# FFN hidden-activation transpose moved from VectorE block transposes to TensorE transposes into the up-projection PSUM banks, with the head/rest split, Strassen-style sums and semaphore counts reworked per token tile

A Trainium2 kernel in raw Bass, reviewed for correctness before it was run.

## The reference

~~~python
import math
import jax, jax.numpy as jnp
from jax import lax
import numpy as np
D_MODEL = 2048
BATCH = 1
SEQ = 256
DEPTH = 2
N_MIXERS = 2
HEAD_DIM = 64
N_HEADS = D_MODEL // HEAD_DIM
SWA_KV_HEADS = 8
SWA_GROUP = N_HEADS // SWA_KV_HEADS
WINDOW = 128
BLOCK = 128
ROPE_THETA = 500000.0
ROT_DIM = HEAD_DIM // 4
D_FF = int(math.ceil((8 * D_MODEL / 3) / 256) * 256)
N_SWA = (DEPTH + 1) // 2
N_FOX = DEPTH // 2
RMS_EPS = 1e-6
kernel_name = "hybrid_swa_sink_fox_swiglu_sandwich"
def rmsnorm(x, g):
    x32 = x.astype(jnp.float32)
    y = x32 * lax.rsqrt(jnp.mean(x32 * x32, axis=-1, keepdims=True) + RMS_EPS) * g.astype(jnp.float32)
    return y.astype(x.dtype)
def rotary_tables(positions, dtype):
    inv_freq = ROPE_THETA ** (-jnp.arange(0, ROT_DIM, 2, dtype=jnp.float32) / ROT_DIM)
    ang = positions.astype(jnp.float32)[..., None] * inv_freq
    return jnp.cos(ang)[:, :, None, :].astype(dtype), jnp.sin(ang)[:, :, None, :].astype(dtype)
def partial_rotary(x, cos, sin):
    xr, xp = x[..., :ROT_DIM], x[..., ROT_DIM:]
    x1, x2 = xr[..., :ROT_DIM // 2], xr[..., ROT_DIM // 2:]
    rot = jnp.concatenate([x1 * cos - x2 * sin, x2 * cos + x1 * sin], axis=-1)
    return jnp.concatenate([rot, xp], axis=-1)
def swa_sink_attention(h, w_in, sinks, w_out, cos, sin):
    B, S, _ = h.shape
    nblk = S // BLOCK
    qkv = h @ w_in
    qd, kd = N_HEADS * HEAD_DIM, SWA_KV_HEADS * HEAD_DIM
    q = qkv[..., :qd].reshape(B, S, N_HEADS, HEAD_DIM)
    k = qkv[..., qd:qd + kd].reshape(B, S, SWA_KV_HEADS, HEAD_DIM)
    v = qkv[..., qd + kd:].reshape(B, S, SWA_KV_HEADS, HEAD_DIM)
    q = partial_rotary(q, cos, sin)
    k = partial_rotary(k, cos, sin)
    qb = q.reshape(B, nblk, BLOCK, SWA_KV_HEADS, SWA_GROUP, HEAD_DIM)
    def band(t):
        tb = t.reshape(B, nblk, BLOCK, SWA_KV_HEADS, HEAD_DIM)
        prev = jnp.pad(tb[:, :-1], ((0, 0), (1, 0), (0, 0), (0, 0), (0, 0)))
        return jnp.concatenate([prev, tb], axis=2)
    kband, vband = band(k), band(v)
    scale = HEAD_DIM ** -0.5
    s = jnp.einsum('bnqkgd,bnskd->bnkgqs', qb, kband).astype(jnp.float32) * scale
    q_loc = jnp.arange(BLOCK)[:, None]
    s_loc = jnp.arange(2 * BLOCK)[None, :]
    rel = BLOCK + q_loc - s_loc
    in_win = (rel >= 0) & (rel < WINDOW)
    has_prev = (jnp.arange(nblk) > 0)[:, None, None] | (s_loc >= BLOCK)[None]
    valid = (in_win[None] & has_prev)[None, :, None, None]
    s = jnp.where(valid, s, -jnp.inf)
    sink = sinks.astype(jnp.float32).reshape(SWA_KV_HEADS, SWA_GROUP)[None, None, :, :, None, None]
    m = jnp.maximum(jnp.max(s, axis=-1, keepdims=True), sink)
    p = jnp.exp(s - m)
    denom = jnp.sum(p, axis=-1, keepdims=True) + jnp.exp(sink - m)
    probs = (p / denom).astype(v.dtype)
    out = jnp.einsum('bnkgqs,bnskd->bnqkgd', probs, vband).reshape(B, S, N_HEADS * HEAD_DIM)
    return out @ w_out
def forgetting_attention(h, w_in, b_f, w_out):
    B, S, _ = h.shape
    nblk = S // BLOCK
    hd = N_HEADS * HEAD_DIM
    proj = h @ w_in
    q = proj[..., :hd].reshape(B, S, N_HEADS, HEAD_DIM)
    k = proj[..., hd:2 * hd].reshape(B, S, N_HEADS, HEAD_DIM)
    v = proj[..., 2 * hd:3 * hd].reshape(B, S, N_HEADS, HEAD_DIM)
    f_logit = proj[..., 3 * hd:]
    log_f = jax.nn.log_sigmoid(f_logit.astype(jnp.float32) + b_f.astype(jnp.float32))
    c = jnp.transpose(jnp.cumsum(log_f, axis=1), (0, 2, 1))
    key_pos = jnp.arange(S)
    scale = HEAD_DIM ** -0.5
    def block(i):
        start = i * BLOCK
        qi = lax.dynamic_slice_in_dim(q, start, BLOCK, axis=1)
        ci = lax.dynamic_slice_in_dim(c, start, BLOCK, axis=2)
        s = jnp.einsum('bqhd,bshd->bhqs', qi, k).astype(jnp.float32) * scale
        s = s + ci[..., :, None] - c[:, :, None, :]
        t_pos = start + jnp.arange(BLOCK)
        s = jnp.where(key_pos[None, :] <= t_pos[:, None], s, -jnp.inf)
        p = jax.nn.softmax(s, axis=-1).astype(v.dtype)
        return jnp.einsum('bhqs,bshd->bqhd', p, v)
    out = lax.map(block, jnp.arange(nblk))
    out = jnp.transpose(out, (1, 0, 2, 3, 4)).reshape(B, S, hd)
    return out @ w_out
def swiglu_ffn(h, w_gate_up, w_down):
    gu = h @ w_gate_up
    gate, up = gu[..., :D_FF], gu[..., D_FF:]
    return (jax.nn.silu(gate) * up) @ w_down
def setup_inputs(seed: int = 0) -> dict:
    key = jax.random.key(seed)
    ks = jax.random.split(key, 10)
    f32 = jnp.float32
    x = jax.random.normal(ks[0], (BATCH, SEQ, D_MODEL), f32)
    positions = jnp.broadcast_to(jnp.arange(SEQ, dtype=jnp.int32), (BATCH, SEQ)).astype(jnp.int32)
    norm_gains = 1.0 + 0.05 * jax.random.normal(ks[1], (DEPTH, 4, D_MODEL), f32)
    swa_in_dim = (N_HEADS + 2 * SWA_KV_HEADS) * HEAD_DIM
    swa_w_in = jax.random.normal(ks[2], (N_SWA, D_MODEL, swa_in_dim), f32) * D_MODEL ** -0.5
    swa_sinks = 0.5 * jax.random.normal(ks[3], (N_SWA, N_HEADS), f32)
    swa_w_out = jax.random.normal(ks[4], (N_SWA, N_HEADS * HEAD_DIM, D_MODEL), f32) * (N_HEADS * HEAD_DIM) ** -0.5
    fox_in_dim = 3 * N_HEADS * HEAD_DIM + N_HEADS
    fox_w_in = jax.random.normal(ks[5], (N_FOX, D_MODEL, fox_in_dim), f32) * D_MODEL ** -0.5
    fox_b_f = 2.0 + 0.5 * jax.random.normal(ks[6], (N_FOX, N_HEADS), f32)
    fox_w_out = jax.random.normal(ks[7], (N_FOX, N_HEADS * HEAD_DIM, D_MODEL), f32) * (N_HEADS * HEAD_DIM) ** -0.5
    ffn_w_gate_up = jax.random.normal(ks[8], (DEPTH, D_MODEL, 2 * D_FF), f32) * D_MODEL ** -0.5
    ffn_w_down = jax.random.normal(ks[9], (DEPTH, D_FF, D_MODEL), f32) * D_FF ** -0.5
    return {"x": x, "positions": positions, "norm_gains": norm_gains,
            "swa_w_in": swa_w_in, "swa_sinks": swa_sinks, "swa_w_out": swa_w_out,
            "fox_w_in": fox_w_in, "fox_b_f": fox_b_f, "fox_w_out": fox_w_out,
            "ffn_w_gate_up": ffn_w_gate_up, "ffn_w_down": ffn_w_down}
def reference(x, positions, norm_gains, swa_w_in, swa_sinks, swa_w_out,
              fox_w_in, fox_b_f, fox_w_out, ffn_w_gate_up, ffn_w_down):
    cos, sin = rotary_tables(positions, x.dtype)
    for i in range(DEPTH):
        g = norm_gains[i]
        h = rmsnorm(x, g[0])
        if i % N_MIXERS == 0:
            j = i // N_MIXERS
            y = swa_sink_attention(h, swa_w_in[j], swa_sinks[j], swa_w_out[j], cos, sin)
        else:
            j = i // N_MIXERS
            y = forgetting_attention(h, fox_w_in[j], fox_b_f[j], fox_w_out[j])
        x = x + rmsnorm(y, g[1])
        h = rmsnorm(x, g[2])
        y = swiglu_ffn(h, ffn_w_gate_up[i], ffn_w_down[i])
        x = x + rmsnorm(y, g[3])
    return x
_drawn_inputs = setup_inputs
def setup_inputs(seed=0):
    import zlib
    import numpy as np
    out = dict(_drawn_inputs(seed))
    spreads = {}
    factors = {}
    for name, (base, spread) in spreads.items():
        noise = np.random.default_rng([zlib.crc32(name.encode()), seed]).standard_normal(out[name].shape)
        drawn = base * np.exp(spread * noise) if base else spread * noise
        out[name] = __import__('jax').numpy.asarray(drawn.astype(out[name].dtype))
    for name, factor in factors.items():
        out[name] = (out[name] * factor).astype(out[name].dtype)
    return out
~~~

## The kernel before

This version passed the check below.

Parts that the change does not touch are left out, as marked.

~~~python
from contextlib import ExitStack
import concourse.bass as bass
import numpy as np
from concourse import mybir
from concourse.alu_op_type import AluOpType as ALU
F32 = mybir.dt.float32
F32R = mybir.dt.float32r
I32 = mybir.dt.int32
ACT = mybir.ActivationFunctionType
AX = mybir.AxisListType
P = 128
D = 2048
SEQ = 256
NT = SEQ // P
KT = D // P
CH = 512
NC_D = D // CH
DH = 64
NH = D // DH
GH = CH // DH
NG = NH // GH
KV = 8
D_FF = 5632
FG = D_FF // CH
ROT = DH // 4
HALF = ROT // 2
EPS = 1e-6
SCALE = DH ** -0.5
THETA = 500000.0
NEG = -1.0e30
LOWEST = -3.0e38
ON_PE = 1
UT = 16
STEPS = NT * UT
RING = 24
STAGE = 8
PAIR = 2
NSTAGE = STAGE // PAIR
LOOP_UNITS = 3
FFN_LOOP_UNITS = 4
FFN_UNITS = 2 * FG + 1
SWA_UNITS = 2 + NG
FOX_UNITS = 3 * NG
U_SWA = 0
U_SWA_OUT = U_SWA + SWA_UNITS
U_FFN = [U_SWA_OUT + NC_D, 0]
U_FOX = U_FFN[0] + FFN_UNITS
U_FOX_OUT = U_FOX + FOX_UNITS
U_FFN[1] = U_FOX_OUT + NC_D
U_END = U_FFN[1] + FFN_UNITS
NPROD = 7
GW = FG - 1
NP_LAYER = 2 * GW
B11, B21, B22, T1, T2, T3, T4 = range(NPROD)
PRODUCTS = (B11, B21, T1, T2, B22, T3, T4)
BUFFER = {B11: 0, T1: 0, T2: 0, T4: 0, B22: 1, T3: 1, B21: 2}
ADDED = {T1: (0, 1), T3: (0, 1), T2: (1, 1), T4: (1, 0)}
PRODUCT_STEPS = ({18: 0, 20: 1, 22: 2, 24: 3, 26: 4, 29: 5}, {8: 0, 11: 1, 14: 2, 17: 3, 20: 4, 24: 5})
LAST_PRODUCT, LAST_ADDED = 3, 5
ADD_STEPS = ({20: 0, 22: 1, 24: 2, 26: 3, 28: 4, 31: 5}, {10: 0, 13: 1, 16: 2, 19: 3, 22: 4, 26: 5})
PAIR_HI = ({5: (0, T1), 20: (0, T2), 22: (0, T3), 28: (0, T4), 24: (1, B11), 26: (1, B21), 31: (1, B22)},
           {5: (0, T1), 13: (0, T2), 14: (0, T3), 22: (0, T4), 16: (1, B11), 19: (1, B21), 26: (1, B22)})
HIDDEN_SPLIT = 9
S_HI_STEPS = {12: 0, 14: 1}
TURNED_STEPS = {2: 0, 4: 1, 6: 2, 8: 3}
LOADS_AT = (3, 3)
STD = dict(scores={8: (0, 1), 22: (2, 3)},
           maxima={8: (0, 1), 10: (2, 3), 22: (4, 5), 24: (6, 7)},
           exps={9: 0, 10: 1, 12: 2, 13: 3, 23: 4, 24: 5, 26: 6, 27: 7},
           scaled={11: 0, 15: 1, 25: 2, 29: 3},
           stored={12: 0, 16: 1, 28: 2, 32: 3}, loaded={20: 0, 24: 1, 40: 2, 44: 3},
           pv={42: (0, 1), 60: (2, 3)}, out={43: 0, 61: 1})
LAST = dict(scores={8: (0, 1), 24: (2,), 31: (3,)},
# ... lines 74 to 78 left out
FOX = dict(scores={14: (0, 1), 34: (2, 3)},
# ... lines 80 to 83 left out
FOX_LAST = dict(scores={18: (0, 1), 38: (2,), 50: (3,)},
# ... lines 85 to 88 left out
QK_ATTENDED = 22
HP = GH // 2
X0_STEPS = {1: (22, 24, 26, 28), 2: (25, 27, 29, 31), 3: (22, 24, 26, 28)}
X0_REST_STEPS = {1: (24, 26, 28, 30), 2: (27, 29, 31, 32), 3: (24, 26, 28, 30)}
Y_GAIN_STEPS = {2: (23, 28, 30), 4: (23, 27)}
X_STEPS = {1: (8, 11, 14, 18), 2: (11, 13, 15, 19), 3: (8, 11, 14, 18)}
X_REST_STEPS = {1: (10, 13, 16, 20), 2: (8, 12, 15, 20), 3: (10, 13, 16, 20)}
FG_STEPS = dict(split=34, gate=42, copy=44, turn=46, z=48, exp=50, log=52, cumulate=56, read=57)
HIDDEN_TURNED = {(1, 17): (0, 0), (1, 19): (0, 1)}
HIDDEN_HI = {(1, 25): 0, (2, 5): 1}
HIDDEN_LO_LAST = {(1, 23): 0, (2, 9): 1}
Q = 32
KEYS_TURNED = (1, 4, 7, 13)
QUERIES_TURNED = (18, 22)
EARLY_O = {20: (0, 0), 22: (1, 0), 24: (2, 0), 28: (0, 1), 30: (1, 1)}
EARLY_O_FOX = {17: (0, 0), 18: (1, 0), 19: (2, 0), 20: (3, 0), 22: (4, 0), 24: (5, 0), 28: (0, 1), 30: (1, 1)}
LATE_O = {0: [(2, 1)], 3: [(3, 0), (3, 1)], 14: [(4, 0), (4, 1)], 31: [(5, 0), (5, 1)],
          44: [(6, 0), (6, 1)], 66: [(7, 0), (7, 1)]}
LATE_O_FOX = {0: [(2, 1)], 2: [(3, 1)], 4: [(4, 1)], 6: [(5, 1)], 34: [(6, 0), (6, 1)], 56: [(7, 0), (7, 1)]}
OUT_LAST = tuple((c, t, 12, 16) for c in range(3) for t in range(2))
OUT_PHASES = ((0, 0, 0, 6), (0, 1, 0, 6), (0, 0, 6, 8), (0, 1, 6, 8), (1, 0, 0, 8), (1, 1, 0, 8),
              (0, 0, 8, 10), (0, 1, 8, 10), (1, 0, 8, 10), (1, 1, 8, 10), (2, 0, 0, 10), (2, 1, 0, 10),
              (0, 0, 10, 12), (0, 1, 10, 12), (1, 0, 10, 12), (1, 1, 10, 12), (2, 0, 10, 12), (2, 1, 10, 12)) + OUT_LAST
OUT_PHASES_FOX = ((0, 0, 0, 10), (0, 1, 0, 10), (0, 0, 10, 12), (0, 1, 10, 12),
                  (1, 0, 0, 12), (1, 1, 0, 12), (2, 0, 0, 12), (2, 1, 0, 12)) + OUT_LAST
OUT_STEPS = [[(c, t, j) for c, t, first, end in phases for j in range(first, end)] for phases in (OUT_PHASES, OUT_PHASES_FOX)]
OUT_TILES = [[(c, j) for c, t, j in steps if t == 0] for steps in OUT_STEPS]
INTERLEAVED = 3
OUT_READ = {77: (0, 0), 81: (0, 1), 85: (1, 0), 89: (1, 1), 93: (2, 0), 97: (2, 1)}
OUT_GAIN = {84: (0, 0), 88: (1, 0), 92: (0, 1), 98: (1, 1), 102: (0, 2), 106: (1, 2)}
def ffn_index(u):
# ... lines 120 to 122 left out
    return None
def pair_unit(u):
    f = ffn_index(u)
    return f is not None and 2 <= f[1] < 2 * FG
def pair_number(u):
    layer, n = ffn_index(u)
    return NP_LAYER * layer + n - 2
# ... lines 130 to 197 left out
PLACE, BEFORE = ring_places()
# ... lines 199 to 209 left out
MADE = made_order()
# ... lines 211 to 222 left out
TR = transposes_in_order()
TR_LOOP = TR[("qk", U_FOX + 7, 1)] - TR[("qk", U_FOX + 4, 1)]
def build(nc, x, positions, norm_gains, swa_w_in, swa_sinks, swa_w_out,
          fox_w_in, fox_b_f, fox_w_out, ffn_w_gate_up, ffn_w_down, out):
    with ExitStack() as ctx:
        def sb(name, shape, dt=F32):
            return ctx.enter_context(nc.sbuf_tensor(name, shape, dt))
        def sem(name):
            return ctx.enter_context(nc.semaphore(name))
# ... lines 232 to 261 left out
        KB = 1024
# ... lines 263 to 279 left out
        h_hi = at("h_hi", 0, [P, 4, SEQ], F32R)
        h_lo = at("h_lo", 4 * KB, [P, 4, SEQ], F32R)
        h_sb = at("h_sb", 8 * KB, [P, NT, CH])
        h_t = at("h_t", 12 * KB, [P, 4, SEQ])
        diag = at("diag", 40 * KB, [P, P])
        s_hi = at("s_hi", 44 * KB, [P, 4, 2, P], F32R)
        s_lo = at("s_lo", 48 * KB, [P, 4, 2, P], F32R)
        s_sb = at("s_sb", 8 * KB, [P, 4, 2, P])
        x_base = x_sb.manual_sbuf_range[0] if x_sb.manual_sbuf_range else nc.lookup_mloc(x_sb).addr
        down_w = [[nc.alloc_sbuf_tensor_at(f"down_w{n}", [P, 2, CH], F32, offset=x_base + 4 * KB * n) for n in range(3)],
                  [nc.alloc_sbuf_tensor_at("down_w3", [P, 2, CH], F32, offset=x_base + 12 * KB)]
                  + [at(f"down_w{n}", (16 + 4 * n) * KB, [P, 2, CH]) for n in (4, 5)]]
        ssq_end = at("ssq_end", 41 * KB, [P, NC_D + 1])
        fg_raw = at("fg_raw", 0, [P, KT, NH])
        fg_hl = at("fg_hl", 2 * KB, [P, KT, 2, NH], F32R)
        fg_hi, fg_lo = fg_hl[:, :, 0], fg_hl[:, :, 1]
        tri = at("tri", 6 * KB, [P, P])
# ... lines 297 to 302 left out
        bank = [ctx.enter_context(nc.psum_tensor(f"bank{b}", [P, CH], F32)) for b in range(8)]
# ... lines 304 to 328 left out
        y_gained, x_new = sem("y_gained"), sem("x_new")
        x_sum = sem("x_sum")
        x_saved, x_back = sem("x_saved"), sem("x_back")
        down_loaded = [[sem(f"down_loaded{n}{r}") for r in range(3)] for n in range(2)]
        sum_made = {T1: sem("t1_made"), T2: sem("t2_made"), T3: sem("t3_made"), T4: sem("t4_made")}
        pair_hi, pair_lo = sem("pair_hi"), sem("pair_lo")
        h_turned = sem("h_turned")
        s_made, s_hi_made, s_lo_made = sem("s_made"), sem("s_hi_made"), sem("s_lo_made")
        pair_done, pair_added = sem("pair_done"), sem("pair_added")
        x_squared, pre_mean, pre_rstd = sem("x_squared"), sem("pre_mean"), sem("pre_rstd")
        xt_done, xt_hi, xt_lo = sem("xt_done"), sem("xt_hi"), sem("xt_lo")
        fg_loaded, fg_hi_made, fg_lo_made, fg_done = sem("fg_loaded"), sem("fg_hi_made"), sem("fg_lo_made"), sem("fg_done")
        zt_read, z_done, z_summed = sem("zt_read"), sem("z_done"), sem("z_summed")
# ... lines 342 to 350 left out
        x_dram = nc.dram_tensor("x_scratch", (SEQ, D), F32, kind="Internal").ap().rearrange("(t p) n -> p t n", p=P)
        cum_dram = nc.dram_tensor("cum_scratch", (NH, SEQ), F32, kind="Internal").ap()
        p_dram = [nc.dram_tensor(f"p_scratch{m}", (P, 6 * P), F32, kind="Internal").ap() for m in range(HP)]
        first_dram = [nc.dram_tensor(f"first_scratch{m}", (P, 6 * P), F32, kind="Internal").ap() for m in range(HP)]
# ... lines 355 to 395 left out
        def wait_stg_turned(eng, u, i, t):
# ... lines 397 to 403 left out
            else:
                eng.wait_ge(qk_turned, 2 * c + part + 2 * i)
        def tok(t):
            return slice(t * P, (t + 1) * P)
        def col(n):
# ... lines 409 to 414 left out
        def whole_program(loop, unit):
# ... lines 416 to 428 left out
            straight(U_END - 2, U_END)
        def ffn_part(u):
            f = ffn_index(u)
            if f is None:
# ... lines 433 to 446 left out
        def groups(u, s):
            for v, at_step in ((u - 3, s + 3 * STEPS), (u - 2, s + 2 * STEPS), (u - 1, s + STEPS), (u, s)):
                G = attended(v)
# ... lines 450 to 498 left out
        def hidden_transposed(g, t):
            if turned_on_pe(g, t):
                return xt_ps[t][:, :].rearrange("p (k m) -> p k m", k=4)
            return h_t[:, :, tok(t)]
        def wait_transposed(eng, layer, g, i, t):
            if turned_on_pe(g, t):
                eng.wait_ge(ht_last, layer + 1)
            else:
                eng.wait_ge(ht_done, layer + 1)
        def hidden_split(layer, g, t):
            return layer * (GW + 2) + g + 1 + (t if g == GW else 0)
        def wait_swept(eng, u, i, t, n=0):
            ffn = ffn_part(u)
            n_out = out_chunk(u)
            if t == 1 and n_out is not None and n_out < INTERLEAVED:
                eng.wait_ge(tile_used, UT * (u - n_out) + 40 + 4 * n_out)
            elif t == 1:
                eng.wait_ge(tile_used, UT * u + (4 * (n + 1) if ffn and ffn[2] == 2 else UT) + per_loop(u) * i)
            elif ffn is None:
                eng.wait_ge(proj_done, mixer_unit(u) + 1 + LOOP_UNITS * i)
            elif ffn[2] < 2:
                eng.wait_ge((gate_done, up_done)[ffn[2]], ffn[0] * FG + ffn[1] + 1 + 2 * i)
            else:
                eng.wait_ge(down_done, NC_D * ffn[0] + n + 1)
        def x_part(b, t, q):
            k = NT * q + t if b == 0 else NC_D * t + q
# ... lines 525 to 528 left out
        ENDS = {U_FFN[0] - 1: 1, U_FOX - 1: 2, U_FFN[1] - 1: 3, U_END - 1: 4}
        block = ctx.enter_context(nc.Block())
        @block.sync
        def _(sp):
            def load_x(t, q):
                sp.dma_start(x_sb[:, t, col(q)], x[0, tok(t), col(q)]).then_inc(x_loaded[2 * q + t], 16)
            def store_probabilities(G, m):
                sp.wait_ge(first_turned, HP * G + m + 1)
# ... lines 537 to 567 left out
            def unit(u, i):
                for pr in range(UT // PAIR):
# ... lines 570 to 579 left out
                    if U_SWA_OUT <= u < U_FFN[0]:
                        for a, rows in enumerate(weights(u, i, pr)):
                            sp.dma_start(to[DH * a:DH * (a + 1)], rows).then_inc(raw_loaded[slot], 16)
                    else:
                        sp.dma_start(to, weights(u, i, pr)).then_inc(raw_loaded[slot], 16)
                    if u == 0 and pr == 1:
                        load_x(1, 0)
# ... lines 587 to 589 left out
            for t in range(NT):
                for q in range(NC_D):
                    if (t, q) == (1, ON_PE):
                        continue
                    if (t, q) == (1, NC_D - 1):
                        for h in range(2):
                            sp.wait_ge(x_new, 8 * 3 + 4 * t + q + h)
                            sp.dma_start(out[0, tok(t), half(h)], x_sb[:, t, half(h)]).then_inc(stored, 16)
                        continue
                    sp.wait_ge(x_new, 8 * 3 + 4 * t + q + (0 if t and q > ON_PE else 1))
                    sp.dma_start(out[0, tok(t), col(q)], x_sb[:, t, col(q)]).then_inc(stored, 16)
            sp.wait_ge(stored, 16 * NT * NC_D)
            sp.wait_ge(pe_stored, 16)
        @block.scalar
        def _(act):
            act.dma_start(gains_in[:, :], norm_gains.rearrange("l g (k p) -> (l g k) p", p=P)).then_inc(gains_loaded, 16)
            def round_tile(u, i, j):
# ... lines 607 to 613 left out
                if row is None:
                    nc.scalar.activation(ring_hi[:, PLACE[u, j], :], src, ACT.Identity).then_inc(hi_ready, 1)
                else:
                    nc.scalar.activation(ring_hi[:, PLACE[u, j], :], src, ACT.Identity,
                                         scale=g_t[:, row * KT + j:row * KT + j + 1]).then_inc(hi_ready, 1)
            def round_pair(u, i, k):
                q = pair_number(u)
                p = NPROD * q + k
                if k in ADDED:
                    act.wait_ge(sum_made[k], 16 * (q + 1) + 64 * i)
                else:
                    act.wait_ge(down_loaded[q % 2][BUFFER[k]], 16 * (q // 2 + 1) + 32 * i)
                wait_place(act, ("pair", p), i, u)
                nc.scalar.activation(ring_hi[:, PLACE["pair", p]:PLACE["pair", p] + 2, :], down_w[q % 2][BUFFER[k]][:, :, :], ACT.Identity).then_inc(pair_hi, 1)
            def hidden_heads(u, i):
                q = pair_number(u)
                layer, g, _ = ffn_part(u)
                act.wait_ge(h_turned, q // 2 + 1 + 2 * i)
                if q > 0:
                    act.wait_ge(pair_done, NPROD * q + 4 * NPROD * i)
                nc.scalar.activation(h_hi[:, :, :], h_t[:, :, :], ACT.Identity).then_inc(ht_hi, 1)
            def sum_heads(u, i, half):
                act.wait_ge(s_made, 2 * pair_number(u) + 3 + half + 8 * i)
                nc.scalar.activation(s_hi[:, 2 * half:2 * half + 2], s_sb[:, 2 * half:2 * half + 2], ACT.Identity).then_inc(s_hi_made, 1)
            def x_heads(b, t, q):
                n, ps = x_part(b, t, q)
                act.wait_ge(xt_done, n + 1)
                nc.scalar.activation(a_hi[:, 4 * q:4 * q + 4, tok(t)],
                                     ps[:, :].rearrange("p (k m) -> p k m", k=4), ACT.Identity).then_inc(xt_hi, 1)
            def x_squares(b, t):
                act.wait_ge(xt_done, x_part(b, t, NC_D - 1)[0] + 1)
# ... lines 645 to 648 left out
            def read_projection(u, i, t):
# ... lines 650 to 666 left out
                if 0 < u < U_FOX and not is_v(u):
                    dst = dst.rearrange("p (h a d) -> p a h d", a=2, d=DH)
                    src = src.rearrange("p (a h d) -> p a h d", a=2, d=DH)
                nc.scalar.activation(dst, src, ACT.Identity, scale=pre_r[:, t:t + 1]).then_inc(proj_read, 1)
            def read_queries(u, t):
                act.wait_ge(tr_done, TR[("qk", u, t)] + 1)
                nc.scalar.activation(q_t[:, :, tok(t)], turn_bank(u, t)[:, :].rearrange("p (k m) -> p k m", k=GH // 2),
                                     ACT.Identity).then_inc(tr_read, 1)
            def exponentials(G, i, j):
                n = GH * G + j
# ... lines 677 to 686 left out
            def read_output(G, i, g4):
                act.wait_ge(pv_done, 2 * G + g4 + 1 + 2 * i)
                first = 4 * (G % NG) + 2 * g4 + 4 * i
                nc.scalar.activation(o_t[:, bass.ds(first, 2), :], o_ps[:, :].rearrange("p (k m) -> p k m", k=2),
                                     ACT.Identity).then_inc(o_read, 1)
            def o_heads(layer, kp, t):
                G, g4 = divmod(kp, 2)
# ... lines 694 to 700 left out
                else:
                    wait_swept(act, last, 0, t)
                nc.scalar.activation(a_hi[:, 2 * kp:2 * kp + 2, tok(t)], head_outputs(kp, t), ACT.Identity).then_inc(ot_hi[t], 1)
            def forget_gate(s):
                if s == FG_STEPS["split"]:
                    act.wait_ge(fg_scaled, 1)
                    nc.scalar.activation(fg_hi, fg_raw[:, :, :], ACT.Identity).then_inc(fg_hi_made, 1)
                if s == FG_STEPS["exp"]:
                    act.wait_ge(fz_dve, 2)
# ... lines 710 to 712 left out
            def unit(u, i):
                ffn = ffn_part(u)
                for s in range(STEPS):
# ... lines 716 to 746 left out
                    if ffn:
                        layer, g, part = ffn
                        f = layer * FG + g
                        if part == 1 and s in (0, 2):
                            t = s // 2
                            wait_swept(act, u - 1, i, t)
                            act.wait_ge(pre_rstd, 2 * (2 * layer + 1) + t + 1)
                            if g > 0:
                                act.wait_ge(s_lo_made, 2 * (layer * GW + g) + 4 * i)
                            nc.scalar.activation(h_sb[:, t, :], main[t][:, :], ACT.Silu,
                                                 scale=pre_r[:, t:t + 1]).then_inc(gate_read, 1)
                        if pair_unit(u) and part == 0 and s == HIDDEN_SPLIT:
                            hidden_heads(u, i)
                        if pair_unit(u) and part == 0 and s in S_HI_STEPS:
                            sum_heads(u, i, S_HI_STEPS[s])
                        if (part, s) in HIDDEN_HI and g == GW:
                            t = HIDDEN_HI[part, s]
                            wait_transposed(act, layer, g, i, t)
                            act.wait_ge(pair_done, NPROD * (NP_LAYER * (layer + 1) - (1 - t)) + (1 - t) * 2)
                            nc.scalar.activation(h_hi[:, :, tok(t)], hidden_transposed(g, t), ACT.Identity).then_inc(ht_hi, 1)
                    if u in ENDS:
                        b = ENDS[u]
# ... lines 769 to 787 left out
            def squares_of_y(b, t, n):
                f = b // 2 - 1
                act.wait_ge(y_added, 8 * f + 4 * t + n + 1)
                to = ssq_end[:, n:n + 1] if (b, t) == (4, 1) else ssq[:, t, n:n + 1]
                nc.scalar.activation(main[n][:, :], y_sb[:, t, col(n)], ACT.Square, accum_out=to).then_inc(y_squared, 1)
            x_heads(0, 0, 0)
            act.wait_ge(gains_made, 1)
# ... lines 795 to 809 left out
            act.wait_ge(post_rstd, 8)
            nc.scalar.activation(diag[:, :], ident[:, :], ACT.Identity, scale=post_r[:, 1:2]).then_inc(diag_made, 1)
            act.wait_ge(pe_summed, 1)
            nc.scalar.activation(x_sb[:, 1, col(ON_PE)], gate_ps[1][:, :], ACT.Identity).then_inc(pe_read, 1)
            act.wait_ge(pe_read, 1)
            act.dma_start(out[0, tok(1), col(ON_PE)], x_sb[:, 1, col(ON_PE)]).then_inc(pe_stored, 16)
        @block.vector
        def _(dve):
            def rest_tile(u, i, j):
# ... lines 819 to 822 left out
                if row is None:
                    nc.vector.tensor_tensor(lo, src, hi, ALU.subtract).then_inc(lo_ready, 1)
                else:
                    nc.vector.scalar_tensor_tensor(out=lo, in0=src, scalar=g_t[:, row * KT + j:row * KT + j + 1], in1=hi,
                                                   op0=ALU.mult, op1=ALU.subtract).then_inc(lo_ready, 1)
            def rest_pair(u, i, k):
                p = NPROD * pair_number(u) + k
                dve.wait_ge(pair_hi, MADE[pair_number(u), k] + 4 * NPROD * i)
                both = slice(PLACE["pair", p], PLACE["pair", p] + 2)
                nc.vector.tensor_tensor(ring_lo[:, both, :], down_w[pair_number(u) % 2][BUFFER[k]][:, :, :],
                                        ring_hi[:, both, :].bitcast(F32), ALU.subtract).then_inc(pair_lo, 1)
            def turn_group(u, i, a):
                layer, g, _ = ffn_part(u)
                if a == 0:
                    dve.wait_ge(hidden, 2 * (layer * FG + g - 1) + 2 + 4 * i)
                for b in range(P // Q):
                    src = h_sb[Q * a:Q * (a + 1), :, :].rearrange("p t (k b j) -> p t k b j", k=4, j=Q)[:, :, :, b, :]
                    dst = h_t[Q * b:Q * (b + 1), :, :].rearrange("p k (t a i) -> p t k a i", t=NT, i=Q)[:, :, :, a, :]
                    last = nc.vector.transpose(dst, src)
                if a == P // Q - 1:
                    last.then_inc(h_turned, 1)
            def hidden_rests(u, i):
                layer, g, _ = ffn_part(u)
                dve.wait_ge(ht_hi, hidden_split(layer, g - 1, 0) + 2 * i)
                nc.vector.tensor_tensor(h_lo[:, :, :], h_t[:, :, :], h_hi[:, :, :].bitcast(F32), ALU.subtract).then_inc(ht_lo, 1)
            def sum_hidden(u, i):
                made = 2 * pair_number(u) + 8 * i
                a11, a12, a21, a22 = (h_t[:, 2 * k:2 * k + 2, tok(t)] for t in range(NT) for k in range(2))
                s_to = [s_sb[:, n] for n in range(4)]
                nc.vector.tensor_tensor(s_to[0], a21, a22, ALU.subtract).then_inc(s_made, 1)
                nc.vector.tensor_tensor(s_to[3], a11, a21, ALU.subtract).then_inc(s_made, 1)
                dve.wait_ge(s_made, made + 1)
                nc.vector.tensor_tensor(s_to[1], s_to[0], a11, ALU.subtract).then_inc(s_made, 1)
                dve.wait_ge(s_made, made + 3)
                nc.vector.tensor_tensor(s_to[2], s_to[1], a12, ALU.add).then_inc(s_made, 1)
            def sum_rests(u, i, half):
                dve.wait_ge(s_hi_made, pair_number(u) + half + 1 + 4 * i)
                part = slice(2 * half, 2 * half + 2)
                nc.vector.tensor_tensor(s_lo[:, part], s_sb[:, part], s_hi[:, part].bitcast(F32), ALU.subtract).then_inc(s_lo_made, 1)
            def add_pair(u, i, k):
                q = pair_number(u)
# ... lines 864 to 880 left out
                if k in (3, 5):
                    nc.vector.tensor_tensor(dst, dst, ps[:, :], ALU.subtract).then_inc(pair_added, 1)
                else:
                    nc.vector.tensor_tensor(dst, ps[:, :], dst, ALU.add).then_inc(pair_added, 1)
            def x_rests(b, t, q):
# ... lines 886 to 888 left out
                nc.vector.tensor_tensor(a_lo[:, 4 * q:4 * q + 4, tok(t)], ps[:, :].rearrange("p (k m) -> p k m", k=4),
                                        hi, ALU.subtract).then_inc(xt_lo, 1)
            def x_mean(b, t):
                if b == 0:
# ... lines 893 to 898 left out
            def y_mean(b, t):
# ... lines 900 to 903 left out
                src = ssq_end[:, :] if (b, t) == (4, 1) else ssq[:, t, :]
                nc.vector.tensor_reduce(post_ms[:, t:t + 1], src, AX.X, ALU.add).then_inc(post_sum, 1)
                dve.wait_ge(post_sum, 2 * (b - 1) + t + 1)
                nc.vector.tensor_scalar(post_ms[:, t:t + 1], post_ms[:, t:t + 1], 1.0 / D, EPS, ALU.mult, ALU.add).then_inc(post_mean, 1)
# ... lines 908 to 922 left out
            def read_transposed(u, i, t):
                n = TR[("qk", u, t)]
                dve.wait_ge(tr_done, n + 1 + TR_LOOP * i)
                dst = k_t if u == 0 else q_t
                nc.vector.tensor_copy(dst[:, :, tok(t)], turn_bank(u, t)[:, :].rearrange("p (k m) -> p k m", k=GH // 2)).then_inc(tr_read, 1)
            def turn_keys(u, i, a):
                if a == 0:
# ... lines 930 to 995 left out
            def o_rests(layer, kp, t):
# ... lines 997 to 999 left out
                nc.vector.tensor_tensor(a_lo[:, 2 * kp:2 * kp + 2, tok(t)], head_outputs(kp, t),
                                        a_hi[:, 2 * kp:2 * kp + 2, tok(t)].bitcast(F32), ALU.subtract).then_inc(ot_lo[t], 1)
            def forget_gate(s):
                if s == FG_STEPS["split"] - 4:
# ... lines 1004 to 1006 left out
                if s == FG_STEPS["split"]:
                    dve.wait_ge(fg_hi_made, 1)
                    nc.vector.tensor_tensor(fg_lo, fg_raw[:, :, :], fg_hi.bitcast(F32), ALU.subtract).then_inc(fg_lo_made, 1)
                if s == FG_STEPS["copy"]:
                    dve.wait_ge(fg_done, 1)
# ... lines 1012 to 1026 left out
                if s == FG_STEPS["log"]:
                    dve.wait_ge(fz_act, 2)
                    nc.vector.scalar_tensor_tensor(out=fz[:, 4], in0=fz[:, 0], scalar=0.0, in1=fz[:, 3],
                                                   op0=ALU.min, op1=ALU.subtract).then_inc(fz_dve, 1)
            def read_cumulated():
                dve.wait_ge(cum_done, 1)
                dve.wait_ge(z_done, 1)
                nc.vector.tensor_scalar(cum_t[:, :], gate_ps[0][0:NH, 0:SEQ], -1.0 / SCALE, None, ALU.mult).then_inc(cum_made, 1)
            def unit(u, i):
                ffn = ffn_part(u)
                for s in range(STEPS):
# ... lines 1038 to 1093 left out
                    if ffn:
# ... lines 1095 to 1102 left out
                        if last and (part, s) in HIDDEN_LO_LAST:
                            t = HIDDEN_LO_LAST[part, s]
                            dve.wait_ge(ht_hi, hidden_split(layer, g, t))
                            nc.vector.tensor_tensor(h_lo[:, :, tok(t)], hidden_transposed(g, t), h_hi[:, :, tok(t)].bitcast(F32),
                                                    ALU.subtract).then_inc(ht_lo, 1)
                        if part == 2 and (s % 4 == 0 and s > 0 or s == STEPS - 1):
                            add_y(u, layer, (s + 1) // 4 - 1)
                        if pair_unit(u) and part == 0:
                            if s in TURNED_STEPS:
                                turn_group(u, i, TURNED_STEPS[s])
                            if s == HIDDEN_SPLIT + 1:
                                hidden_rests(u, i)
                                sum_hidden(u, i)
                            if s - 1 in S_HI_STEPS:
                                sum_rests(u, i, S_HI_STEPS[s - 1])
                        if pair_unit(u - 1) and s == LAST_ADDED:
                            add_pair(u - 1, i, NPROD - 1)
                        if pair_unit(u) and s in ADD_STEPS[part]:
                            add_pair(u, i, ADD_STEPS[part][s])
                    for v, k in pairs_rounded(u, s - 1) if s else pairs_rounded(u - 1, STEPS - 1):
# ... lines 1123 to 1126 left out
            def multiply_gate(u, i, t):
# ... lines 1128 to 1131 left out
                nc.vector.scalar_tensor_tensor(out=h_sb[:, t, :], in0=main[2 + t][:, :], scalar=pre_r[:, t:t + 1],
                                               in1=h_sb[:, t, :], op0=ALU.mult, op1=ALU.mult).then_inc(hidden, 1)
            def turn_hidden(layer, g, t, half):
                if half == 0:
                    dve.wait_ge(hidden, 2 * (layer * FG + g) + t + 1)
                for a in (2 * half, 2 * half + 1):
                    for b in range(P // Q):
# ... lines 1139 to 1142 left out
            def add_y(u, layer, k):
# ... lines 1144 to 1150 left out
                if u == U_END - 1 and k == 2 * NC_D - 1:
                    for h in range(2):
                        dst = y_sb[:, t, half(h)]
                        nc.vector.tensor_tensor(dst, main[n][:, h * CH // 2:(h + 1) * CH // 2], dst, ALU.add).then_inc(y_added, 1)
                    return
                nc.vector.tensor_tensor(dst, main[n][:, :], dst, ALU.add).then_inc(y_added, 1)
            def rotary_angle(n):
                two_pi = 2 * np.pi
# ... lines 1159 to 1221 left out
        def _(pool):
            nc.gpsimd.memset(ident[:, :], 0.0).then_inc(ident_made, 1)
            pool.wait_ge(ident_made, 1)
            nc.gpsimd.affine_select(out=ident[:, :], in_=ident[:, :], compare_op=ALU.not_equal, fill=1.0, base=0,
# ... lines 1226 to 1241 left out
            nc.gpsimd.affine_select(out=mask[:, 1, :], in_=mask[:, 1, :], compare_op=ALU.is_gt, fill=NEG, base=0,
                                    pattern=[[1, P]], channel_multiplier=-1).then_inc(consts_made, 1)
            def rstd(src, dst, t, meaned, count, done):
                pool.wait_ge(meaned, count)
                nc.gpsimd.tensor_tensor(dst[:, t:t + 1], src[:, t:t + 1], half_pow[:, :], ALU.pow).then_inc(done, 1)
            def post(b, t):
                rstd(post_ms, post_r, t, post_mean, 2 * (b - 1) + t + 1, post_rstd)
# ... lines 1249 to 1310 left out
            def sum_weights(q, k):
# ... lines 1312 to 1315 left out
                w = ffn_w_down[layer][g * CH + rows * PAIR * P:g * CH + (rows + 1) * PAIR * P, (2 * h + c) * CH:(2 * h + c + 1) * CH]
                pool.dma_start(to[:, :, :], w.rearrange("(k p) n -> p k n", p=P), accum_op=ALU.add).then_inc(sum_made[k], 16)
            for t in range(NT):
                rstd(pre_ms, pre_r, t, pre_mean, t + 1, pre_rstd)
# ... lines 1320 to 1381 left out
        def _(pe):
# ... lines 1383 to 1453 left out
            def down_pair(u, i, k):
                layer, g, half = ffn_part(u)
                q = pair_number(u)
                p = NPROD * q + PRODUCTS[k]
                loop = 4 * NPROD * i
                if k == 0 and half == 0:
                    pe.wait_ge(ht_lo, hidden_split(layer, g - 1, 0) + 2 * i)
                if half == 0 and k in (2, 4):
                    pe.wait_ge(s_lo_made, q + k // 2 + 4 * i)
                pe.wait_ge(pair_lo, MADE[q, PRODUCTS[k]] + loop)
                added = (NPROD * (q - 1), NPROD * (q - 1) + 2, NPROD * (q - 1) + 5, NPROD * q + 1,
                         NPROD * q + 3, NPROD * q + 4, NPROD * q + 6)[k]
                if added > 0:
                    pe.wait_ge(pair_added, added + loop)
                ps = (first_ps[half], second_ps, third_ps, first_ps[half], third_ps, first_ps[half], first_ps[half])[k]
                for r in range(2):
                    if k in (0, 1, 6):
                        first, t = ((0, 0), (2, 0), None, None, None, None, (2, 1))[k]
                        a_h, a_l = h_hi[:, first + r, tok(t)], h_lo[:, first + r, tok(t)]
                    else:
                        n = (None, None, 0, 1, 2, 3, None)[k]
                        a_h, a_l = s_hi[:, n, r, :], s_lo[:, n, r, :]
                    slot = PLACE["pair", p] + r
                    last = product(ps[:, :], a_h, a_l, ring_hi[:, slot, :], ring_lo[:, slot, :], k < 3 and r == 0, r == 1, True)
                last.then_inc(pair_done, 1)
            def hidden_transposes(f, t):
                pe.wait_ge(hidden, 2 * f + t + 1)
                for k in range(4):
                    last = nc.tensor.transpose(xt_ps[t][:, k * P:(k + 1) * P], h_sb[:, t, k * P:(k + 1) * P], ident[:, :])
                last.then_inc(ht_last, 1)
            def forget_gate():
                pe.wait_ge(fg_lo_made, 1)
                for k in range(KT):
                    if k > 0:
                        nc.tensor.matmul(gate_ps[0][0:NH, 0:SEQ], fg_hi[:, k - 1, :], a_lo[:, k - 1, :], start=False, stop=False)
                    if k == KT - 1:
                        nc.tensor.matmul(gate_ps[0][0:NH, 0:SEQ], fg_hi[:, k, :], a_lo[:, k, :], start=False, stop=False)
# ... lines 1491 to 1497 left out
            def cumulate():
# ... lines 1499 to 1502 left out
                nc.tensor.matmul(dst[0:NH, P:SEQ], fz[:, 4, 0, :], ones[:, :].to_broadcast([P, P]), start=True, stop=False)
                nc.tensor.matmul(dst[0:NH, P:SEQ], fz[:, 4, 1, :], tri[:, :], start=False, stop=True).then_inc(cum_done, 1)
            def input_block(u, t, j):
                b = {0: 0, U_FFN[0]: 1, U_FOX: 2, U_FFN[1]: 3}.get(u)
# ... lines 1507 to 1510 left out
            def accumulator(u, i, t, j):
# ... lines 1512 to 1529 left out
                layer, g, part = ffn
                f = layer * FG + g
                if part < 2:
                    n = 2 * part + t
                    if j == 0:
                        if g > 0:
                            pe.wait_ge((gate_read, hidden)[part], 2 * (f - 1) + t + 1 + 4 * i)
                        elif part == 0:
                            pe.wait_ge(proj_read, 2 * mixer_unit(U_FFN[layer] - 1) + t + 1)
                    return main[n]
                n = j // 4
                if j % 4 == 0:
                    if t == 0:
                        pe.wait_ge(gate_read if n < 2 else hidden, 2 * f + n % 2 + 1)
                    else:
                        pe.wait_ge(y_added, 8 * layer + n + 1)
# ... lines 1546 to 1548 left out
            def unit(u, i):
                ffn = ffn_part(u)
                down = ffn is not None and ffn[2] == 2
                for s in range(STEPS):
# ... lines 1553 to 1565 left out
                    if down and j == 0:
                        pe.wait_ge(ht_lo, hidden_split(ffn[0], ffn[1], t))
                    dst = accumulator(v, i, t, j)
                    a_h, a_l, k = (h_hi, h_lo, j % 4) if down else (a_hi, a_lo, j)
# ... lines 1570 to 1591 left out
                        if s + STEPS * (u - U_FOX) == FG_STEPS["turn"]:
                            transpose_gates()
                        if s + STEPS * (u - U_FOX) == FG_STEPS["cumulate"]:
                            cumulate()
                    else:
                        if ffn[2] == 2 and s == 4:
                            hidden_transposes(ffn[0] * FG + ffn[1], 1)
                        if pair_unit(u) and s in PRODUCT_STEPS[ffn[2]]:
                            down_pair(u, i, PRODUCT_STEPS[ffn[2]][s])
                        if pair_unit(u - 1) and s == LAST_PRODUCT:
                            down_pair(u - 1, i, NPROD - 1)
                    if u in ENDS and ENDS[u] < 4 and s in X0_STEPS[ENDS[u]]:
                        transpose_x(ENDS[u], 0, X0_STEPS[ENDS[u]].index(s))
# ... lines 1605 to 1615 left out
            pe.wait_ge(gains_loaded, 16)
            nc.tensor.transpose(tr_ps[:, 0:P], gains_in[:, :], ident[:, :]).then_inc(gains_tr, 1)
            transpose_x(0, 0, 0)
            keep_busy(5)
# ... lines 1620 to 1623 left out
            pe.wait_ge(y_gained, y_gain_count(4, 1, ON_PE))
            nc.tensor.matmul(gate_ps[1][:, :], diag[:, :], y_sb[:, 1, col(ON_PE)], start=False, stop=True).then_inc(pe_summed, 1)
INPUTS = ["x", "positions", "norm_gains", "swa_w_in", "swa_sinks", "swa_w_out", "fox_w_in", "fox_b_f", "fox_w_out",
          "ffn_w_gate_up", "ffn_w_down"]
def kernel(**inputs):
# ... lines 1629 to 1632 left out
    handles = [nc.dram_tensor(name, a.shape, mybir.dt.from_np(a.dtype), kind="ExternalInput").ap() for name, a in arrays.items()]
    result = nc.dram_tensor("out", arrays["x"].shape, F32, kind="ExternalOutput").ap()
# ... lines 1635 to 1637 left out
~~~

## The change

The hidden activations of each FFN group must be turned before the down projection. VectorE did this with sixteen 32x32 block transposes per group. The change gives the turn to TensorE, which writes each token tile into `main[2 + t]`, the up-projection bank that is idle during the next gate unit. ScalarE takes the rounded heads and VectorE the rests straight from PSUM, one tile at a time. A small SBUF copy, `h_first`, keeps the block sums to one PSUM operand each, and the whole chain starts earlier in the unit.

~~~diff
--- before.py
+++ after.py
@@ -59,11 +59,11 @@
 LAST_PRODUCT, LAST_ADDED = 3, 5
 ADD_STEPS = ({20: 0, 22: 1, 24: 2, 26: 3, 28: 4, 31: 5}, {10: 0, 13: 1, 16: 2, 19: 3, 22: 4, 26: 5})
 PAIR_HI = ({5: (0, T1), 20: (0, T2), 22: (0, T3), 28: (0, T4), 24: (1, B11), 26: (1, B21), 31: (1, B22)},
            {5: (0, T1), 13: (0, T2), 14: (0, T3), 22: (0, T4), 16: (1, B11), 19: (1, B21), 26: (1, B22)})
-HIDDEN_SPLIT = 9
-S_HI_STEPS = {12: 0, 14: 1}
-TURNED_STEPS = {2: 0, 4: 1, 6: 2, 8: 3}
+S_HI_STEPS = {8: 0, 10: 1}
+TURNED_STEPS = {1: 0, 3: 1}
+HIDDEN_SPLIT = {3: 0, 5: 1}
 LOADS_AT = (3, 3)
 STD = dict(scores={8: (0, 1), 22: (2, 3)},
            maxima={8: (0, 1), 10: (2, 3), 22: (4, 5), 24: (6, 7)},
            exps={9: 0, 10: 1, 12: 2, 13: 3, 23: 4, 24: 5, 26: 6, 27: 7},
@@ -284,8 +284,9 @@
         diag = at("diag", 40 * KB, [P, P])
         s_hi = at("s_hi", 44 * KB, [P, 4, 2, P], F32R)
         s_lo = at("s_lo", 48 * KB, [P, 4, 2, P], F32R)
         s_sb = at("s_sb", 8 * KB, [P, 4, 2, P])
+        h_first = at("h_first", 40 * KB, [P, 2 * P])
         x_base = x_sb.manual_sbuf_range[0] if x_sb.manual_sbuf_range else nc.lookup_mloc(x_sb).addr
         down_w = [[nc.alloc_sbuf_tensor_at(f"down_w{n}", [P, 2, CH], F32, offset=x_base + 4 * KB * n) for n in range(3)],
                   [nc.alloc_sbuf_tensor_at("down_w3", [P, 2, CH], F32, offset=x_base + 12 * KB)]
                   + [at(f"down_w{n}", (16 + 4 * n) * KB, [P, 2, CH]) for n in (4, 5)]]
@@ -331,9 +332,9 @@
         x_saved, x_back = sem("x_saved"), sem("x_back")
         down_loaded = [[sem(f"down_loaded{n}{r}") for r in range(3)] for n in range(2)]
         sum_made = {T1: sem("t1_made"), T2: sem("t2_made"), T3: sem("t3_made"), T4: sem("t4_made")}
         pair_hi, pair_lo = sem("pair_hi"), sem("pair_lo")
-        h_turned = sem("h_turned")
+        h_turned, h_copied = sem("h_turned"), sem("h_copied")
         s_made, s_hi_made, s_lo_made = sem("s_made"), sem("s_hi_made"), sem("s_lo_made")
         pair_done, pair_added = sem("pair_done"), sem("pair_added")
         x_squared, pre_mean, pre_rstd = sem("x_squared"), sem("pre_mean"), sem("pre_rstd")
         xt_done, xt_hi, xt_lo = sem("xt_done"), sem("xt_hi"), sem("xt_lo")
@@ -505,9 +506,9 @@
                 eng.wait_ge(ht_last, layer + 1)
             else:
                 eng.wait_ge(ht_done, layer + 1)
         def hidden_split(layer, g, t):
-            return layer * (GW + 2) + g + 1 + (t if g == GW else 0)
+            return layer * 2 * FG + 2 * g + t + 1
         def wait_swept(eng, u, i, t, n=0):
             ffn = ffn_part(u)
             n_out = out_chunk(u)
             if t == 1 and n_out is not None and n_out < INTERLEAVED:
@@ -624,15 +625,17 @@
                 else:
                     act.wait_ge(down_loaded[q % 2][BUFFER[k]], 16 * (q // 2 + 1) + 32 * i)
                 wait_place(act, ("pair", p), i, u)
                 nc.scalar.activation(ring_hi[:, PLACE["pair", p]:PLACE["pair", p] + 2, :], down_w[q % 2][BUFFER[k]][:, :, :], ACT.Identity).then_inc(pair_hi, 1)
-            def hidden_heads(u, i):
+            def hidden_heads(u, i, t):
                 q = pair_number(u)
                 layer, g, _ = ffn_part(u)
-                act.wait_ge(h_turned, q // 2 + 1 + 2 * i)
+                act.wait_ge(h_turned, q + t + 1 + 4 * i)
                 if q > 0:
                     act.wait_ge(pair_done, NPROD * q + 4 * NPROD * i)
-                nc.scalar.activation(h_hi[:, :, :], h_t[:, :, :], ACT.Identity).then_inc(ht_hi, 1)
+                nc.scalar.activation(h_hi[:, :, tok(t)], main[2 + t][:, :].rearrange("p (k m) -> p k m", k=4), ACT.Identity).then_inc(ht_hi, 1)
+                if t == 1:
+                    nc.scalar.activation(h_first[:, :], main[3][:, 0:2 * P], ACT.Identity).then_inc(h_copied, 1)
             def sum_heads(u, i, half):
                 act.wait_ge(s_made, 2 * pair_number(u) + 3 + half + 8 * i)
                 nc.scalar.activation(s_hi[:, 2 * half:2 * half + 2], s_sb[:, 2 * half:2 * half + 2], ACT.Identity).then_inc(s_hi_made, 1)
             def x_heads(b, t, q):
@@ -754,10 +757,10 @@
                             if g > 0:
                                 act.wait_ge(s_lo_made, 2 * (layer * GW + g) + 4 * i)
                             nc.scalar.activation(h_sb[:, t, :], main[t][:, :], ACT.Silu,
                                                  scale=pre_r[:, t:t + 1]).then_inc(gate_read, 1)
-                        if pair_unit(u) and part == 0 and s == HIDDEN_SPLIT:
-                            hidden_heads(u, i)
+                        if pair_unit(u) and part == 0 and s in HIDDEN_SPLIT:
+                            hidden_heads(u, i, HIDDEN_SPLIT[s])
                         if pair_unit(u) and part == 0 and s in S_HI_STEPS:
                             sum_heads(u, i, S_HI_STEPS[s])
                         if (part, s) in HIDDEN_HI and g == GW:
                             t = HIDDEN_HI[part, s]
@@ -830,26 +833,19 @@
                 dve.wait_ge(pair_hi, MADE[pair_number(u), k] + 4 * NPROD * i)
                 both = slice(PLACE["pair", p], PLACE["pair", p] + 2)
                 nc.vector.tensor_tensor(ring_lo[:, both, :], down_w[pair_number(u) % 2][BUFFER[k]][:, :, :],
                                         ring_hi[:, both, :].bitcast(F32), ALU.subtract).then_inc(pair_lo, 1)
-            def turn_group(u, i, a):
+            def hidden_rests(u, i, t):
                 layer, g, _ = ffn_part(u)
-                if a == 0:
-                    dve.wait_ge(hidden, 2 * (layer * FG + g - 1) + 2 + 4 * i)
-                for b in range(P // Q):
-                    src = h_sb[Q * a:Q * (a + 1), :, :].rearrange("p t (k b j) -> p t k b j", k=4, j=Q)[:, :, :, b, :]
-                    dst = h_t[Q * b:Q * (b + 1), :, :].rearrange("p k (t a i) -> p t k a i", t=NT, i=Q)[:, :, :, a, :]
-                    last = nc.vector.transpose(dst, src)
-                if a == P // Q - 1:
-                    last.then_inc(h_turned, 1)
-            def hidden_rests(u, i):
-                layer, g, _ = ffn_part(u)
-                dve.wait_ge(ht_hi, hidden_split(layer, g - 1, 0) + 2 * i)
-                nc.vector.tensor_tensor(h_lo[:, :, :], h_t[:, :, :], h_hi[:, :, :].bitcast(F32), ALU.subtract).then_inc(ht_lo, 1)
+                dve.wait_ge(ht_hi, hidden_split(layer, g - 1, t) + 4 * i)
+                nc.vector.tensor_tensor(h_lo[:, :, tok(t)], main[2 + t][:, :].rearrange("p (k m) -> p k m", k=4),
+                                        h_hi[:, :, tok(t)].bitcast(F32), ALU.subtract).then_inc(ht_lo, 1)
             def sum_hidden(u, i):
                 made = 2 * pair_number(u) + 8 * i
-                a11, a12, a21, a22 = (h_t[:, 2 * k:2 * k + 2, tok(t)] for t in range(NT) for k in range(2))
-                s_to = [s_sb[:, n] for n in range(4)]
+                a11, a12, a21, a22 = (main[2 + t][:, 2 * k * P:2 * (k + 1) * P] for t in range(NT) for k in range(2))
+                a21 = h_first[:, :]
+                dve.wait_ge(h_copied, pair_number(u) // 2 + 1 + 2 * i)
+                s_to = [s_sb[:, n].rearrange("p k m -> p (k m)") for n in range(4)]
                 nc.vector.tensor_tensor(s_to[0], a21, a22, ALU.subtract).then_inc(s_made, 1)
                 nc.vector.tensor_tensor(s_to[3], a11, a21, ALU.subtract).then_inc(s_made, 1)
                 dve.wait_ge(s_made, made + 1)
                 nc.vector.tensor_tensor(s_to[1], s_to[0], a11, ALU.subtract).then_inc(s_made, 1)
@@ -1107,12 +1103,11 @@
                                                     ALU.subtract).then_inc(ht_lo, 1)
                         if part == 2 and (s % 4 == 0 and s > 0 or s == STEPS - 1):
                             add_y(u, layer, (s + 1) // 4 - 1)
                         if pair_unit(u) and part == 0:
-                            if s in TURNED_STEPS:
-                                turn_group(u, i, TURNED_STEPS[s])
-                            if s == HIDDEN_SPLIT + 1:
-                                hidden_rests(u, i)
+                            if s - 1 in HIDDEN_SPLIT:
+                                hidden_rests(u, i, HIDDEN_SPLIT[s - 1])
+                            if s - 2 in HIDDEN_SPLIT and HIDDEN_SPLIT[s - 2] == 1:
                                 sum_hidden(u, i)
                             if s - 1 in S_HI_STEPS:
                                 sum_rests(u, i, S_HI_STEPS[s - 1])
                         if pair_unit(u - 1) and s == LAST_ADDED:
@@ -1456,9 +1451,9 @@
                 q = pair_number(u)
                 p = NPROD * q + PRODUCTS[k]
                 loop = 4 * NPROD * i
                 if k == 0 and half == 0:
-                    pe.wait_ge(ht_lo, hidden_split(layer, g - 1, 0) + 2 * i)
+                    pe.wait_ge(ht_lo, hidden_split(layer, g - 1, 1) + 4 * i)
                 if half == 0 and k in (2, 4):
                     pe.wait_ge(s_lo_made, q + k // 2 + 4 * i)
                 pe.wait_ge(pair_lo, MADE[q, PRODUCTS[k]] + loop)
                 added = (NPROD * (q - 1), NPROD * (q - 1) + 2, NPROD * (q - 1) + 5, NPROD * q + 1,
@@ -1475,13 +1470,13 @@
                         a_h, a_l = s_hi[:, n, r, :], s_lo[:, n, r, :]
                     slot = PLACE["pair", p] + r
                     last = product(ps[:, :], a_h, a_l, ring_hi[:, slot, :], ring_lo[:, slot, :], k < 3 and r == 0, r == 1, True)
                 last.then_inc(pair_done, 1)
-            def hidden_transposes(f, t):
-                pe.wait_ge(hidden, 2 * f + t + 1)
+            def hidden_transposes(f, i, t, to, signal):
+                pe.wait_ge(hidden, 2 * f + t + 1 + 4 * i)
                 for k in range(4):
-                    last = nc.tensor.transpose(xt_ps[t][:, k * P:(k + 1) * P], h_sb[:, t, k * P:(k + 1) * P], ident[:, :])
-                last.then_inc(ht_last, 1)
+                    last = nc.tensor.transpose(to[:, k * P:(k + 1) * P], h_sb[:, t, k * P:(k + 1) * P], ident[:, :])
+                last.then_inc(signal, 1)
             def forget_gate():
                 pe.wait_ge(fg_lo_made, 1)
                 for k in range(KT):
                     if k > 0:
@@ -1533,8 +1528,10 @@
                     n = 2 * part + t
                     if j == 0:
                         if g > 0:
                             pe.wait_ge((gate_read, hidden)[part], 2 * (f - 1) + t + 1 + 4 * i)
+                            if part == 1:
+                                pe.wait_ge(s_made, 4 * (layer * GW + g) + 8 * i)
                         elif part == 0:
                             pe.wait_ge(proj_read, 2 * mixer_unit(U_FFN[layer] - 1) + t + 1)
                     return main[n]
                 n = j // 4
@@ -1594,9 +1591,12 @@
                         if s + STEPS * (u - U_FOX) == FG_STEPS["cumulate"]:
                             cumulate()
                     else:
                         if ffn[2] == 2 and s == 4:
-                            hidden_transposes(ffn[0] * FG + ffn[1], 1)
+                            hidden_transposes(ffn[0] * FG + ffn[1], 0, 1, xt_ps[1], ht_last)
+                        if pair_unit(u) and ffn[2] == 0 and s in TURNED_STEPS:
+                            t = TURNED_STEPS[s]
+                            hidden_transposes(ffn[0] * FG + ffn[1] - 1, i, t, main[2 + t], h_turned)
                         if pair_unit(u) and s in PRODUCT_STEPS[ffn[2]]:
                             down_pair(u, i, PRODUCT_STEPS[ffn[2]][s])
                         if pair_unit(u - 1) and s == LAST_PRODUCT:
                             down_pair(u - 1, i, NPROD - 1)
~~~

## The check

The check is the build for the chip, then a run in the instruction-level simulator with its race detector on. The run must end, and the outputs must be finite and agree with the reference within bounds. The ways it can end:

A. it passes
B. a data race: two accesses to the same memory (SBUF, PSUM or DRAM) that nothing orders, a PSUM bank conflict among them
C. a semaphore race: a wait that different increments can meet, or an increment or clear that is not ordered with a wait and can change what the wait sees
D. deadlock or hang: instructions wait on each other for ever, whether the build finds the cycle, the simulator stops, or the run times out
E. NaN or inf turns up in an output or on the way
F. wrong values: finite, but they differ from the reference by more than the check allows
G. a read of memory that was never written or still holds another tile's data, or an access out of bounds
H. the build refuses the kernel: no space, an operand or instruction that the hardware rules do not allow, or a check of the builder such as low-precision accumulation
I. the chip stops the program with an error

## The review, before the run

**Banks `main[2]`, `main[3]`.**
- The last reader of the up result is `multiply_gate`, which raises `hidden`. The transposes wait for `2 * f + t + 1 + 4 * i` with f one group back, so they write after that read.
- The next writer is the up sweep of the same g. It now waits for `s_made` at `4 * (layer * GW + g) + 8 * i`.
- With q = 20·layer + 2(g−1), `sum_hidden` starts at 2q and ends at 2q + 4 = 40·layer + 4g, which is that number exactly.
- VectorE's rests precede those sums in its queue. ScalarE's reads precede `h_copied`, which the sums wait for. All readers are covered.
- The down unit's wait on `hidden` of the last group comes later still.

**Counts.**
- `h_turned` rises by 2 per gate pair unit. Since q equals twice the number of earlier such units, `q + t + 1 + 4 * i` is right for two groups per trip.
- `ht_hi` and `ht_lo` rise by 2 for each of 10 groups, plus 2 for the last, so 22 = 2·FG per layer. `hidden_split` gives 22·layer + 2g + t + 1, and its looped users add `4 * i`.
- `h_copied` rises once per group; `pair_number(u) // 2 + 1 + 2 * i` matches.
- The last-group call passes `0, 1, xt_ps[1], ht_last`, the old behaviour.

**Reuse of `h_hi`, `h_lo`, `s_hi`, `s_lo`.** `hidden_heads` still waits for `pair_done` at `NPROD * q`, which includes the seventh product issued at PE step 3 of this unit. The rests follow `ht_hi`, and the `s_hi` writes follow later in ScalarE order.

**`s_sb` over `h_sb` (both at 8 KB).** TensorE now reads `h_sb`. VectorE overwrites it only after `h_copied`, which follows `h_turned` for t = 1, so both transposes have read. The next Silu write waits for `s_lo_made`.

**`h_first`.** It occupies 40–41 KB. `down_w5` ends at 40 KB, `ssq_end` starts at 41 KB, `s_hi` at 44 KB, and `diag` is written only at the very end. The next copy follows the previous group's `s_made` wait in `sum_heads`. Attention buffers in left-out lines may share the range, but they belong to other phases.

**Deadlock.**
- PE step 3 waits for `hidden` of t = 1. The old `turn_group` waited for it at VectorE step 2, so the multiply lies at or before that.
- ScalarE step 3 waits for PE step 3. PE needs tiles 0 to 3 there, which the ring should have rounded in the previous unit. The schedule lines are not shown, so some risk remains.

**Operands and layout.**
- Each sum has one PSUM operand: `h_first − a22`, `a11 − h_first`, `s0 − a11`, `s1 + a12`. This respects the limit in the Trainium skill's PSUM page.
- Column block k of `main[2 + t]` is the turned block k, so the `p (k m) -> p k m` view matches `h_hi[:, :, tok(t)]`.
- a21 is tile 1, blocks 0–1, exactly the copied half.
- The fp32 transpose against `ident` was already used for the last group. The arithmetic is unchanged.
- Transposes fall between matmuls of the gate's accumulation in `main[0]`, a different bank, so no open group loses its bits.

**Least trusted place.** For t = 1, ScalarE raises `ht_hi` and then copies `main[3][:, 0:2 * P]`. VectorE's `hidden_rests` is released by that same `ht_hi` and reads all of `main[3]`. Nothing orders these two reads; `h_copied` is waited for only later, in `sum_hidden`. The PSUM page says that on silicon even two reads of one bank and quadrant by different engines collide. There is no write and so no data hazard, and a detector built on conflicting accesses passes it. One that counts any two engines in a bank would stop here. Waiting for `h_copied` before the second `hidden_rests` would remove the doubt.

Chances: A 0.63, B 0.23, C 0.02, D 0.04, E 0.01, F 0.03, G 0.01, H 0.02, I 0.01.

Forecast: A.

## The result

The version failed with a data race.

~~~text
PsumBankConflict: PSUM bank conflict (core 0): DVE READ(bank3) and the earlier Activation READ(bank3) both use PSUM bank 3, partitions 0-31, and nothing orders them: the earlier instruction is Activation instruction #367 and engine DVE is only synchronized with Activation instructions through #366. Two engines may not access one 2048-byte PSUM bank within the same 32-partition quadrant at the same time, reads included and whether or not their bytes overlap (here partitions 0-127 on Activation and 0-127 on DVE): the bank is one single-ported RAM per partition and the hardware does not arbitrate. On trn2 the NEFF runs to completion and NRT reports TRAINIUM_NC_ERROR_TYPE_PSUM_COLLISION (NRT_EXEC_COMPLETED_WITH_ERR, code 1004), a colliding read can return corrupted data and a colliding Activation or DVE write is mostly dropped; measured for every pairing of a PE write, an Activation read or write and a DVE read or write in one block, clean across quadrants and across banks. Order the two with a semaphore wait, or put them on different banks. (neuron-cc's scheduler fences such pairs, in a pass concourse does not run; Tile serializes the accesses to each PSUM bank.)
Prior Instruction I-3017 : ACT Activation out=[dt.float32@h_first_70_set:[[256, 128], [1, 256]]] in=[dt.float32@bank3_set:[[512, 128], [1, 256]], 0, 1, 0] func=ActivationFunctionType.Identity  update:S[h_copied]++1
Current Instruction I-6743 : DVE TensorTensor wait:S[ht_hi]>=2 out=[dt.float32r@h_lo_63_set+128:[[1024, 128], [256, 4], [1, 128]]] in=[dt.float32@bank3_set:[[512, 128], [1, 512]], dt.float32@h_hi_62_set+128:[[1024, 128], [256, 4], [1, 128]]] op=AluOpType.subtract  update:S[ht_lo]++1
~~~

## The repair

A later version passed the same check. Against the failing version:

~~~diff
--- before.py
+++ after.py
@@ -626,21 +626,23 @@
                     act.wait_ge(down_loaded[q % 2][BUFFER[k]], 16 * (q // 2 + 1) + 32 * i)
                 wait_place(act, ("pair", p), i, u)
                 nc.scalar.activation(ring_hi[:, PLACE["pair", p]:PLACE["pair", p] + 2, :], down_w[q % 2][BUFFER[k]][:, :, :], ACT.Identity).then_inc(pair_hi, 1)
             def hidden_heads(u, i, t):
                 q = pair_number(u)
                 layer, g, _ = ffn_part(u)
                 act.wait_ge(h_turned, q + t + 1 + 4 * i)
                 if q > 0:
                     act.wait_ge(pair_done, NPROD * q + 4 * NPROD * i)
+                if t == 1:
+                    if q > 0:
+                        act.wait_ge(s_made, 2 * q + 8 * i)
+                    nc.scalar.activation(h_first[:, :], main[3][:, 0:2 * P], ACT.Identity).then_inc(h_copied, 1)
                 nc.scalar.activation(h_hi[:, :, tok(t)], main[2 + t][:, :].rearrange("p (k m) -> p k m", k=4), ACT.Identity).then_inc(ht_hi, 1)
-                if t == 1:
-                    nc.scalar.activation(h_first[:, :], main[3][:, 0:2 * P], ACT.Identity).then_inc(h_copied, 1)
             def sum_heads(u, i, half):
                 act.wait_ge(s_made, 2 * pair_number(u) + 3 + half + 8 * i)
                 nc.scalar.activation(s_hi[:, 2 * half:2 * half + 2], s_sb[:, 2 * half:2 * half + 2], ACT.Identity).then_inc(s_hi_made, 1)
             def x_heads(b, t, q):
                 n, ps = x_part(b, t, q)
                 act.wait_ge(xt_done, n + 1)
                 nc.scalar.activation(a_hi[:, 4 * q:4 * q + 4, tok(t)],
                                      ps[:, :].rearrange("p (k m) -> p k m", k=4), ACT.Identity).then_inc(xt_hi, 1)
             def x_squares(b, t):
~~~

## Why

The fault lies in `hidden_heads` on ScalarE and `hidden_rests` on VectorE, for token tile t = 1. ScalarE reads `main[3]` twice in a row:

- `nc.scalar.activation(h_hi[:, :, tok(t)], main[2 + t][:, :].rearrange("p (k m) -> p k m", k=4), ACT.Identity).then_inc(ht_hi, 1)`
- `nc.scalar.activation(h_first[:, :], main[3][:, 0:2 * P], ACT.Identity).then_inc(h_copied, 1)`

VectorE waits with `dve.wait_ge(ht_hi, hidden_split(layer, g - 1, t) + 4 * i)` and then reads all 512 columns of `main[2 + t]`. That wait is met when the first of the two activations completes. The second stands behind it in ScalarE's queue, and nothing holds VectorE until it is done. The wait on `h_copied` stands in `sum_hidden`, which comes after `hidden_rests` in VectorE's order.

The message gives the same picture. The current instruction is the subtract into `h_lo` with `wait:S[ht_hi]>=2`. For the first gate pair unit, layer is 0, g is 1 and i is 0, so `hidden_split(0, 0, 1)` is 0 + 0 + 1 + 1 = 2. The prior instruction is the activation into `h_first` with `update:S[h_copied]++1`.

ScalarE instruction #367 is that copy, and VectorE is ordered only through #366, which is consistent with the `h_hi` activation just before it. Both operands lie in bank 3 and cover partitions 0-127. The tool therefore reports two unordered reads of one bank. The shape does not depend on g or layer, so later gate pair units have the same pair; the run stopped at the first.

The change itself created the hazard. Before it, the heads, rests and sums of the pair units read SBUF (`h_t` and `s_sb`), where no bank rule applied. Moving the source to PSUM put two engines on one bank.

The repair puts the copy in front of the `h_hi` activation. `ht_hi` for t = 1 now rises only at the end of ScalarE's later read of bank 3, in an in-order queue. The wait that VectorE already had thus covers both reads. This is a real ordering and not a silenced check.

By the printed lines the other tile has no such pair. The t = 0 rests read `main[2]`, which ScalarE reads once in `hidden_heads`, with `ht_hi` on that read. In the repaired order `h_copied` rises before the last ScalarE read of `main[3]`. `sum_hidden` is still safe, because `hidden_rests` for t = 1 precedes it on VectorE and waits for `ht_hi`.

The added `act.wait_ge(s_made, 2 * q + 8 * i)` has nothing to do with the reported pair, and it is skipped at q = 0, where the failure arose. It guards `h_first` against being overwritten before the previous group's sums have read it. By the printed lines that was already held. `sum_heads` with half = 1 of the previous group waits for 2·(q − 2) + 3 + 1 + 8i, which is 2q + 8i, earlier in the same queue.

No run shows the move without this wait, so its need is settled only by that count. The evidence also does not show how far the two reads would overlap in time.

## On a chip

Yes, if the two reads overlap: the Trainium skill's PSUM page reports that a ScalarE read and a VectorE read of one bank and quadrant raised the collision error on every execute measured, ending with status 1004, and that colliding readers mostly get wrong data. Here that could spoil `h_lo` or `h_first`, and through them the down products. This rests on that page and the tool message; no run on a chip is shown.

## The review in hindsight

The review found the exact pair, engines and semaphore, named it the least trusted place, and proposed a wait on `h_copied` that would also order it (not run). It then chose A and gave B 0.23.

The step that went wrong is: "There is no write and so no data hazard, and a detector built on conflicting accesses passes it." The review named both kinds of detector and then, without any line to support it, favoured the kind that looks only for pairs with a write, although outcome B of the check names a PSUM bank conflict. The sentence just before cited the PSUM page, which counts read against read as a collision that corrupts data. So the missing write did not make the pair harmless, and an unordered pair on one bank should have set the forecast.

The bank paragraph leaves the same gap. "All readers are covered" is right for what it compares, which is each reader with the next TensorE writer. Listing the four reads of `main[3]` after the transposes (heads, copy, rests and the sum that takes `a22`) by engine, with the ordering between each ScalarE read and each VectorE read, would have shown that only the copy against the rests had none.

The review was right on the counts, and on `h_first` reuse, where it found the guard in `sum_heads` whose value the repair repeats.

## What to carry to other kernels

When an operand moves from SBUF to PSUM, list every ScalarE, VectorE and TensorE access to its bank and require an ordering between each two accesses by different engines that share a 32-partition quadrant, reads against reads included. When one engine reads a bank twice and another engine is released by a semaphore, put the increment on the last of those reads, or wait for both. A found unordered pair of accesses by two of these engines on one bank and quadrant is a failure and not a residual doubt: the PSUM page treats it as a hardware error, and the race detector refused it here.
